# A change to a kernel

A Trainium2 kernel in Tile. Each change is traced through the code before it is run; then its result is given, and at the end why.

## The inputs

From the reference program:

~~~python
D_MODEL = 1024
BATCH = 1
SEQ = 512
DEPTH = 2
HEAD_DIM = 64
N_HEADS = D_MODEL // HEAD_DIM
MIX_WIDTH = N_HEADS * HEAD_DIM
NSA_HEADS = N_HEADS // 2
NSA_KV = 2
NSA_GROUP = NSA_HEADS // NSA_KV
FOX_HEADS = N_HEADS // 4
SB_HEADS = N_HEADS - NSA_HEADS - FOX_HEADS
ROPE_DIM = HEAD_DIM // 4
ROPE_THETA = 500000.0
CMP_LEN = 32
CMP_STRIDE = 16
CMP_HIDDEN = 2 * HEAD_DIM
SEL_LEN = 64
SEL_TOPN = 16
WINDOW = 512
FORCE_SCORE = 1.0e4
Q_BLOCK = 128
SEL_Q_BLOCK = 64
N_GROUPS = 4
EXPERTS_PER_GROUP = 8
N_EXPERTS = N_GROUPS * EXPERTS_PER_GROUP
EXPERT_TOPK = 2
D_EXPERT = D_MODEL // 2
MOE_CHUNK = 256
EPS = 1e-6
NEG = -1e30
KV_W = NSA_KV * HEAD_DIM
IN_SIZES = (NSA_HEADS * HEAD_DIM, KV_W, KV_W, KV_W, KV_W, KV_W, KV_W, NSA_HEADS * 3,
            FOX_HEADS * HEAD_DIM, FOX_HEADS * HEAD_DIM, FOX_HEADS * HEAD_DIM, FOX_HEADS,
            SB_HEADS * HEAD_DIM, SB_HEADS * HEAD_DIM, SB_HEADS * HEAD_DIM)
D_IN = sum(IN_SIZES)
_drawn_inputs = setup_inputs
def setup_inputs(seed: int = 0) -> dict:
    key = jax.random.key(seed)
    ks = jax.random.split(key, 24)
    L, D = DEPTH, D_MODEL
    def nrm(k, shape, s):
        return s * jax.random.normal(k, shape, jnp.float32)
    return {
        'x': nrm(ks[0], (BATCH, SEQ, D), 1.0),
        'c': nrm(ks[1], (BATCH, D), 1.0),
        'norm1_g': 1.0 + nrm(ks[2], (L, D), 0.02),
        'norm2_g': 1.0 + nrm(ks[3], (L, D), 0.02),
        'ada_w': nrm(ks[4], (L, D, 6 * D), 0.5 * D ** -0.5),
        'ada_b': nrm(ks[5], (L, 6 * D), 0.02),
        'w_in': nrm(ks[6], (L, D, D_IN), D ** -0.5),
        'b_forget': 2.0 + nrm(ks[7], (L, FOX_HEADS), 0.1),
        'cmp_pos_k': nrm(ks[8], (L, CMP_LEN, HEAD_DIM), 0.1),
        'cmp_w1_k': nrm(ks[9], (L, CMP_LEN * HEAD_DIM, CMP_HIDDEN), (CMP_LEN * HEAD_DIM) ** -0.5),
        'cmp_w2_k': nrm(ks[10], (L, CMP_HIDDEN, HEAD_DIM), CMP_HIDDEN ** -0.5),
        'cmp_pos_v': nrm(ks[11], (L, CMP_LEN, HEAD_DIM), 0.1),
        'cmp_w1_v': nrm(ks[12], (L, CMP_LEN * HEAD_DIM, CMP_HIDDEN), (CMP_LEN * HEAD_DIM) ** -0.5),
        'cmp_w2_v': nrm(ks[13], (L, CMP_HIDDEN, HEAD_DIM), CMP_HIDDEN ** -0.5),
        'out_norm_g': 1.0 + nrm(ks[14], (L, MIX_WIDTH), 0.02),
        'w_out': nrm(ks[15], (L, MIX_WIDTH, D), MIX_WIDTH ** -0.5),
        'router_group_w': nrm(ks[16], (L, D, N_GROUPS), D ** -0.5),
        'router_group_b': nrm(ks[17], (L, N_GROUPS), 0.01),
        'router_expert_w': nrm(ks[18], (L, D, N_EXPERTS), D ** -0.5),
        'router_expert_b': nrm(ks[19], (L, N_EXPERTS), 0.01),
        'expert_w1': nrm(ks[20], (L, N_EXPERTS, D, D_EXPERT), D ** -0.5),
        'expert_w3': nrm(ks[21], (L, N_EXPERTS, D, D_EXPERT), D ** -0.5),
        'expert_w2': nrm(ks[22], (L, N_EXPERTS, D_EXPERT, D), D_EXPERT ** -0.5),
        'final_g': 1.0 + nrm(ks[23], (D,), 0.02),
    }
def setup_inputs(seed=0):
    import zlib
    import numpy as np
    out = dict(_drawn_inputs(seed))
    spreads = {}
    factors = {'norm1_g': 4.274,
     'norm2_g': 3.572,
     'b_forget': 5.503,
     'cmp_pos_k': 8.0,
     'out_norm_g': 4.489,
     'router_group_b': 8.0,
     'router_expert_b': 7.085,
     'final_g': 2.903}
    for name, (base, spread) in spreads.items():
        noise = np.random.default_rng([zlib.crc32(name.encode()), seed]).standard_normal(out[name].shape)
        drawn = base * np.exp(spread * noise) if base else spread * noise
        out[name] = __import__('jax').numpy.asarray(drawn.astype(out[name].dtype))
    for name, factor in factors.items():
        out[name] = (out[name] * factor).astype(out[name].dtype)
    return out
~~~

## The kernel

This version passes the check below. Parts that the changes do not touch are left out, as marked.

~~~python
import math
from contextlib import ExitStack
import numpy as np
import concourse.bass as bass
import concourse.tile as tile
from concourse import mybir
from concourse.bass import ds
F32 = mybir.dt.float32
F32R = mybir.dt.float32r
BF = mybir.dt.bfloat16
I32 = mybir.dt.int32
AF = mybir.ActivationFunctionType
OP = mybir.AluOpType
AX = mybir.AxisListType.X
PSUM = bass.MemoryType.PSUM
D, S, L = 1024, 512, 2
NE, DE = 32, 512
EPS = 1e-6
NEG = -1e30
NK = D // 128
NT = S // 128
THETA = 500000.0
LOG_EXP = "natural_log_exp_and_others"
C_ID, C_SEL, C_PM, C_VALID, C_COS, C_SIN, C_CCOS, C_CSIN, C_TRI, C_IOTA, C_I16 = (
    0, 128, 129, 130, 131, 643, 1155, 1219, 1283, 1411, 1476)
C_ONE = C_TRI + 127
CF_W = 1492
B_ID, B_CAU, B_STR, B_CMP, B_LT, B_BLK, B_FOX, B_E32 = 0, 128, 256, 384, 512, 640, 768, 1280
CB_W = 1344
S_N1, S_N2, S_ON, S_RB, S_BF, S_PE, S_WR, S_W2K, S_W2V, S_ADA = (
    0, 8, 16, 24, 60, 64, 96, 384, 512, 576)
SM_W = 608
MOD = {"sh1": 0, "sc1": 1, "g1": 2, "sh2": 3, "sc2": 4, "g2": 5}
def constants():
# ... lines 35 to 39 left out
    def tables(pos):
        ang = pos.astype(np.float32)[None, :] * inv[d % 8].astype(np.float32)[:, None]
        c, s = np.cos(ang), np.sin(ang)
        c[d >= 16] = 1.0
        s[d < 8] *= -1
        s[d >= 16] = 0.0
        return c, s
    cf[:, C_COS:C_COS + 512], cf[:, C_SIN:C_SIN + 512] = tables(np.arange(512))
    end = np.tile(np.arange(32) * 16 + 31, 2)
    cf[:, C_CCOS:C_CCOS + 64], cf[:, C_CSIN:C_CSIN + 64] = tables(end)
    cf[:, C_TRI:C_TRI + 128] = p[:, None] <= p[None, :]
    cf[:, C_IOTA:C_IOTA + 65] = np.arange(65)
    cf[:, C_PM] = p % 64 + 1
    cf[::32, C_SEL] = 1.0
    cf[:, C_VALID] = p >= 31
    cf[:, C_I16:C_I16 + 16] = np.arange(16)
    cb = np.zeros((128, CB_W), np.float32)
    k = np.arange(128)
    cb[:, B_ID:B_ID + 128] = np.eye(128)
    cb[:, B_CAU:B_CAU + 128] = np.where(k[None, :] > p[:, None], NEG, 0.0)
    cb[:, B_STR:B_STR + 128] = np.where(k[None, :] >= p[:, None], NEG, 0.0)
    n = np.arange(32)
    for i in range(4):
        bad = (16 * n[None, :] + 31 > 128 * i + p[:, None]) | (n[None, :] == 31)
        cb[:, B_CMP + 32 * i:B_CMP + 32 * i + 32] = np.where(bad, NEG, 0.0)
    cb[:, B_LT:B_LT + 128] = p[:, None] < k[None, :]
    cb[:, B_BLK:B_BLK + 128] = ((p[:, None] // 64) == (k[None, :] // 64)) / 64.0
    for h in range(4):
        cb[h, B_FOX + 128 * h:B_FOX + 128 * h + 128] = 1.0
        cb[32 + h, B_FOX + 128 * h:B_FOX + 128 * h + 128] = 1.0
    e = np.arange(32)
    cb[e, B_E32 + e] = 1.0
    cb[e, B_E32 + 32 + (e ^ 1)] = 1.0
    return cf, cb
RING, RING2 = 3, 5
BUFS = {"L": 18, "W": 8, "P": 4, "o": 6, "us": 4}
SLOTS = {"ring": RING, "ring2": RING2}
ROT = [i ^ 8 if i < 16 else i for i in range(32)]
ADA = (0, 50)
UNITS = ("sb", "nsa", "fox")
class K:
    def __init__(self, ctx, tc, a, taps=None, layers=(0, 1), moe=True):
        self.ctx, self.tc, self.nc, self.a = ctx, tc, tc.nc, a
        self.taps = taps or {}
        self.layers, self.moe_on = layers, moe
        self.P = ctx.enter_context(tc.tile_pool(name="persist", bufs=1))
        self.free = {"ring": RING}
        self.pools = {"ring": ctx.enter_context(tc.tile_pool(name="ring", bufs=RING))}
        self.tiles, self.todo = {}, []
        self.pend = None
        self.flip = 0
        self.plan()
        self.run()
    def steps(self, l):
        first = l == self.layers[0]
        ada = [("ada", l, nm, c) for nm in ("g1", "sh2", "sc2", "g2") for c in range(2)]
        if first and len(self.layers) > 1:
            ada += [("ada", 1, nm, c) for nm in ("sh1", "sc1") for c in range(2)]
        st = [("ada", l, nm, c) for c in range(2) for nm in ("sc1", "sh1")] if first else []
        st += [("ln",), ("v", 2), ("qk", 6), ("qk", 7)]
        rest = self.order()
        at = [round(ADA[0] + (ADA[1] - ADA[0]) * i / len(ada)) for i in range(len(ada))]
        for i, x in enumerate(rest):
            st.append(x)
            while at and at[0] <= i:
                st.append(ada.pop(0))
                at.pop(0)
        return st + ada
    def order(self):
        nsa = lambda pr: [("nsa",)] * 8
        return ([("sb",)] * 9 + [("v", 0), ("qk", 2), ("qk", 3), ("qk", 0), ("cmp",), ("qk", 1), ("wo", (6, 7))]
                + nsa(0) + [("qk", 4)] + nsa(1) + [("qk", 5)] + nsa(2) + [("v", 1)] + nsa(3) + [("nsa",)]
                + [("fox",)] * 9 + [("wo", (0, 1)), ("router",), ("wo", (2, 3, 4)), ("wo", (5,))])
    def plan(self):
        a, t = self.a, self.todo
        for l in self.layers:
            for s in self.steps(l):
                if s[0] == "ada":
                    _, m, nm, c = s
                    col = MOD[nm] * 1024 + c * 512
                    for h in range(2):
                        src = a["ada_w"][m].rearrange("(k p) n -> p k n", p=128)[:, 4 * h:4 * h + 4, col:col + 512]
                        t.append((("ada", m, nm, c, h), src, [128, 4, 512]))
                elif s[0] == "qk":
                    t.append((("wqk", l, s[1]), a["wqk"][l, s[1]], [128, NK, 256]))
# ... lines 125 to 128 left out
                elif s[0] == "cmp":
                    for kv in "kv":
                        src = a["cmp_w1_" + kv][l].rearrange("(m p) n -> p m n", p=128)
                        t.append((("cmp", l, kv), src, [128, 16, 128]))
                elif s[0] == "wo":
                    for k in s[1]:
                        t.append((("wo", l, k), a["w_out"][l, 128 * k:128 * k + 128, :], [128, D]))
            if self.moe_on:
                for e in range(NE):
                    for h in range(2):
                        for w in ("w1", "w3"):
                            src = a["expert_" + w][l, e].rearrange("(k p) n -> p k n", p=128)[:, 4 * h:4 * h + 4, :]
                            t.append(((w, l, e, h), src, [128, 4, 512]))
                    for h in range(2):
                        src = a["expert_w2"][l, e].rearrange("(k p) n -> p k n", p=128)[:, 2 * h:2 * h + 2, :]
                        t.append((("w2", l, e, h), src, [128, 2, 1024]))
        self.next = 0
    def pump(self):
        while self.next < len(self.todo):
            key, src, shape = self.todo[self.next]
            own = key[0] in ("w1", "w2", "w3") and key[1] == self.layer
            pool = next((p for p, n in self.free.items() if n and (p == "ring" or own)), None)
            if pool is None:
                return
            self.next += 1
            self.free[pool] -= 1
            x = self.pools[pool].tile(shape, F32, name="ring_" + "_".join(map(str, key)), tag=pool, bufs=SLOTS[pool])
            self.nc.sync.dma_start(out=x, in_=src)
            self.tiles[key] = x, pool
    def get(self, *key):
        if key not in self.tiles:
            self.pump()
        return self.tiles[key][0]
    def done(self, *key):
        self.free[self.tiles.pop(key)[1]] += 1
        self.pump()
    def tap(self, name, ap):
        if name in self.taps:
            self.nc.sync.dma_start(out=self.taps[name], in_=ap)
    def ev(self, out, in_):
        self.flip ^= 1
        if self.flip:
            self.nc.scalar.copy(out, in_)
        else:
            self.nc.vector.tensor_copy(out, in_)
    def split(self, hi, lo, x, he=None, le=None):
        (he or self.nc.scalar.copy)(hi, x)
        (le or self.nc.vector).tensor_sub(lo, x, hi)
    def t4(self, tag, shape, dt, name):
        return (self.P if tag == "L" else self.M).tile(shape, dt, name=name, tag=tag, bufs=BUFS[tag])
    def bank(self, name="bank"):
        if self.nb == 8:
            tag = "up" if name == "up" else "b"
        else:
            tag = "T" if name in ("T", "Sc", "hn", "lg", "cmp_p", "cmp_q", "cmp_r") else "pj"
        return self.ps.tile([128, 512], F32, name=name, tag=tag, bufs={"b": 6, "up": 2, "T": 2, "pj": 2}[tag])
    def banks2(self, name):
        return self.ps.tile([128, 2, 512], F32, name=name, tag="S", bufs=2)
    def run(self):
# ... lines 188 to 190 left out
        self.cT = P.tile([128, NK], F32, name="cT")
        nc.gpsimd.dma_start(out=self.cT, in_=a["c"])
        self.x = P.tile([128, NT, D], F32, name="x")
        self.cf = P.tile([128, CF_W], F32, name="cf")
# ... lines 195 to 199 left out
        for l in self.layers:
            self.layer = l
            with ExitStack() as c:
                self.M = c.enter_context(self.tc.tile_pool(name=f"mix{l}", bufs=1, reuse_waits="tile"))
                self.ps = c.enter_context(self.tc.tile_pool(name=f"mps{l}", bufs=1, space=PSUM, reuse_waits="tile"))
                self.nb = 4
                self.mixer()
            if self.moe_on:
                with ExitStack() as c:
                    self.M = c.enter_context(self.tc.tile_pool(name=f"moe{l}", bufs=1, reuse_waits="tile"))
                    self.ps = c.enter_context(self.tc.tile_pool(name=f"eps{l}", bufs=1, space=PSUM, reuse_waits="tile"))
                    self.nb = 8
                    self.pools["ring2"], self.free["ring2"] = self.M, RING2
                    self.moe()
                    del self.pools["ring2"], self.free["ring2"]
        self.final()
    def consts(self):
        nc, P, a = self.nc, self.P, self.a
        self.ones_bf = P.tile([128, 128], BF, name="ones_bf")
        nc.vector.memset(self.ones_bf, 1.0)
        self.ident = self.cf[:, C_ID:C_ID + 128]
        self.eps = P.tile([128, 1], F32, name="eps")
        nc.vector.memset(self.eps, EPS)
        e = P.tile([128, NK], F32, name="silu_e")
        nc.scalar.activation(e, self.cT, AF.Exp, scale=-1.0)
        nc.vector.tensor_scalar_add(e, e, 1.0)
        nc.vector.reciprocal(e, e)
        nc.vector.tensor_mul(self.cT, self.cT, e)
    def late(self):
        nc, P, a = self.nc, self.P, self.a
        load = lambda out, in_: self.tc.keep_in_program_order(nc.gpsimd.dma_start(out=out, in_=in_))
        self.cbf = P.tile([128, B_BLK], BF, name="cbf")
        self.cr = P.tile([128, CB_W - B_BLK], F32R, name="cr")
        for o, out in ((0, self.cbf), (B_BLK, self.cr)):
            w = out.shape[1]
            cb = self.t4("L", [128, w], F32, "cb")
            load(cb, a["cb"][:, o:o + w])
            nc.vector.tensor_copy(out, cb)
# ... lines 238 to 240 left out
    def smalls(self, l, load=None):
        nc = self.nc
        load = load or nc.gpsimd.dma_start
        if l not in self.sm:
            self.sm[l] = self.P.tile([128, SM_W], F32, name=f"sm{l}")
            load(out=self.sm[l], in_=self.a["sm"][l])
            self.gr[l] = self.P.tile([128, 512], F32, name=f"gr{l}")
            for i in range(4):
                load(out=self.gr[l][32 * i:32 * i + 1, :], in_=self.a["adag"][l, i:i + 1, :])
            self.mods[l] = self.P.tile([128, 32], F32, name=f"mods{l}")
    def ada(self, l, nm, c):
        nc = self.nc
        self.ada_flush()
        s = self.M.tile([128, 512], F32, name="ada_s")
        one = self.cf[:, C_SEL:C_SEL + 1]
        if l == self.layers[0] and nm in ("sh1", "sc1"):
            p = self.bank("ada_p")
            for h in range(2):
                w = self.get("ada", l, nm, c, h)
                for j in range(4):
                    nc.tensor.matmul(p[32 * j:32 * j + 32, :], self.cT[:, 4 * h + j:4 * h + j + 1].to_broadcast([128, 32]),
                                     w[:, j, :], start=h == 0, stop=h == 1, skip_group_check=True,
                                     tile_position=(0, 32 * j))
                self.done("ada", l, nm, c, h)
            nc.scalar.copy(s, p)
# ... lines 266 to 280 left out
    def ada_flush(self):
        if self.pend:
            self.ada_sum(*self.pend)
            self.pend = None
    def ada_sum(self, l, nm, c, s, one):
        nc = self.nc
        q = self.bank("ada_q")
        if nm in ("g1", "g2"):
            i = 32 * ({"g1": 0, "g2": 2}[nm] + c)
            nc.tensor.matmul(q, one.to_broadcast([128, 128]), s, start=True, stop=True)
            r = self.gr[l][i:i + 1, :]
            nc.vector.tensor_add(r, r, q[i:i + 1, :])
            return
        i = {"sh1": 0, "sc1": 1, "sh2": 2, "sc2": 3}[nm]
        for j in range(4):
            nc.tensor.matmul(q[:, j:j + 1], s[:, 128 * j:128 * j + 128], one,
                             start=j == 0, stop=j == 3, skip_group_check=True)
        o = 8 * i + 4 * c
        m = self.mods[l][:, o:o + 4]
# ... lines 300 to 303 left out
    def gate_rows(self, l, g, out):
        for c in range(2):
            i = 32 * ({"g1": 0, "g2": 2}[g] + c)
            p = self.bank("gb_p")
            self.nc.tensor.matmul(p, self.cf[i:i + 1, C_SEL:C_SEL + 1].to_broadcast([1, 128]), self.gr[l][i:i + 1, :], start=True, stop=True,
                                  tile_position=(i, 0))
            if g == "g1":
                self.ev(out[:, 512 * c:512 * c + 512], p)
            else:
                for b in range(2):
                    self.ev(out[64 * b:64 * b + 64, b ^ c, :], p[64 * b:64 * b + 64, :])
    def rstd(self, t, junk, table=False):
        nc = self.nc
        ss = self.M.tile([128, 2], F32, name="ss", bufs=4)
        nc.scalar.activation(junk, self.x[:, t, :], AF.Square, accum_out=ss[:, 0:1])
        if table:
            self.tc.keep_in_program_order(nc.scalar.preload_act_table_set(LOG_EXP))
        nc.scalar.activation(ss[:, 1:2], ss[:, 0:1], AF.Ln, scale=1.0 / D, bias=self.eps)
        nc.scalar.activation(ss[:, 1:2], ss[:, 1:2], AF.Exp, scale=-0.5)
        return ss[:, 1:2]
    def add_to_x(self, p, t, c):
        x = self.x[:, t, 512 * c:512 * c + 512]
        self.nc.vector.tensor_add(x, x, p)
# ... lines 327 to 348 left out
    def ln1(self, l):
# ... lines 350 to 352 left out
        n1 = {}
        self.h = [self.t4("L", [128, 2, 512], F32R, f"h{k}") for k in range(NK)]
        def norm(pr):
            for t in (2 * pr, 2 * pr + 1):
                n1[t] = self.t4("P", [128, D], F32, "nrm")
                nc.vector.tensor_scalar_mul(n1[t], self.x[:, t, :], self.rstd(t, n1[t], t == 0))
        def turn(pr, kh):
# ... lines 360 to 365 left out
            for k in range(4):
                kk = 4 * kh + k
                f = self.us((128, 256))
                nc.vector.tensor_scalar(f, p[:, k, :], mods[:, 8 + kk:9 + kk], mods[:, kk:kk + 1], op0=OP.mult, op1=OP.add)
                h = self.h[kk]
                self.split(h[:, 0, r], h[:, 1, r], f, le=nc.gpsimd if k % 2 else nc.vector)
        for i in range(2):
# ... lines 373 to 378 left out
    def us(self, shape=(128, 512), dt=F32):
        return self.M.tile(list(shape), dt, name="us", bufs=BUFS["us"])
    def proj_qk(self, l, c):
        nc, M = self.nc, self.M
        w = self.get("wqk", l, c)
        kind = ("q", "q", "z", "k", "q", "k", "q", "k")[c]
        if kind == "z":
            self.Z = self.t4("L", [128, 4, 32, 8], F32, "Z")
        pre = self.banks2("pj2") if c >= 6 else None
        for s in range(2):
            parts = []
            for h in range(2):
                wh = self.t4("W", [128, 4, 128], F32R, "wh")
                wl = self.t4("W", [128, 4, 128], F32R, "wl")
                self.split(wh, wl, w[:, 4 * h:4 * h + 4, 128 * s:128 * s + 128], le=nc.gpsimd)
                parts.append((wh, wl))
# ... lines 395 to 400 left out
            if kind == "z":
                nc.scalar.copy(u.rearrange("p (q t) -> p q t", q=2), p.rearrange("p (t q) -> p q t", q=2))
                for g in range(2):
                    z = self.Z[:, 2 * s + g].rearrange("p n m -> p (n m)")
                    for q in range(2):
                        nc.sync.dma_start(out=z[64 * q:64 * q + 64], in_=u[64 * g:64 * g + 64, 256 * q:256 * q + 256])
                continue
            nc.scalar.activation(u, p, AF.Identity, scale=0.125 if kind == "q" else 1.0)
            if c < 4:
# ... lines 410 to 413 left out
                nc.vector.tensor_add(u, u, r)
            hl = self.t4("L", [128, 2, 512], F32R, f"{kind}{c}{s}")
            self.split(hl[:, 0, :], hl[:, 1, :], u)
            if kind == "q":
# ... lines 418 to 421 left out
    def proj_v(self, l, g):
        nc, M = self.nc, self.M
        W = 284 if g == 0 else 256
        if g == 0:
            v = M.tile([128, NT, W], F32, name="v0")
        else:
            v = self.t4("L", [128, NT, W], F32, f"v{g}")
        parts = []
        for h in range(2 if g == 0 else 1):
            w = self.get("wv", l, g, h)
            for j in range(0, w.shape[1], 2):
                wh = self.t4("W", [128, 2, W], F32R, "vh")
                wl = self.t4("W", [128, 2, W], F32R, "vl")
                self.split(wh, wl, w[:, j:j + 2, :], le=nc.gpsimd)
                parts.append((wh, wl))
# ... lines 437 to 452 left out
        if g == 0:
            self.gp1 = M.tile([128, NT, 24], F32, name="gp1")
# ... lines 455 to 458 left out
    def forget(self, l):
        nc, M = self.nc, self.M
        f = M.tile([128, NT, 4], F32, name="fx")
        nc.vector.tensor_add(f, self.V[0][:, :, 280:284], self.sm[l][:, None, S_BF:S_BF + 4].to_broadcast([128, NT, 4]))
        e = M.tile([128, NT, 4], F32, name="fe")
# ... lines 464 to 469 left out
        for t in range(NT):
            if t < NT - 1:
                n = 512 - 128 * (t + 1)
                nc.tensor.matmul(p[0:4, 128 * (t + 1):512], f[:, t, :], self.cf[:, C_ONE:C_ONE + 1].to_broadcast([128, n]),
                                 start=t == 0, stop=False, skip_group_check=True)
            nc.tensor.matmul(p[0:4, 128 * t:128 * t + 128], f[:, t, :], self.cf[:, C_TRI:C_TRI + 128],
                             start=False, stop=True, skip_group_check=True)
        self.fr = M.tile([128, 512], F32R, name="fr")
        nc.vector.memset(self.fr.bitcast(F32), 0.0)
# ... lines 479 to 481 left out
    def compress(self, l):
        nc, M, sm = self.nc, self.M, self.sm[l]
        X = [self.t4("L", [128, 4, 8, 32], F32, f"X{h}") for h in range(2)]
# ... lines 485 to 493 left out
        for m in range(8):
            for h in range(2):
                for c in range(4):
                    nc.tensor.matmul(p[32 * c:32 * c + 32, 0:128], X[h][:, c, m, :], w[c // 2][:, 8 * h + m, :],
                                     start=m == 0 and h == 0, stop=m == 7 and h == 1, skip_group_check=True,
                                     tile_position=(0, 32 * c))
        for kv in "kv":
            self.done("cmp", l, kv)
        e = M.tile([128, 128], F32, name="cmp_e", tag="cp", bufs=2)
# ... lines 503 to 508 left out
        h = M.tile([128, 128], F32, name="cmp_h", tag="cp", bufs=2)
# ... lines 510 to 513 left out
        r = self.bank("cmp_r")
        nc.tensor.matmul(r[:, 0:64], sm[:, S_W2K:S_W2K + 128], h[:, 0:64], start=True, stop=True)
        for g in range(2):
            nc.tensor.matmul(r[:, 64 + 64 * g:128 + 64 * g],
                             h4[:, g].rearrange("p a n -> p (a n)"),
                             sm[:, S_W2V:S_W2V + 64], start=False, stop=True, skip_group_check=True)
        u = M.tile([128, 64], F32, name="cmp_u")
        nc.scalar.copy(u, r[:, 0:64])
        self.cv = M.tile([128, 2, 64], F32, name="cv")
        nc.vector.tensor_copy(self.cv, r[:, 64:192].rearrange("p (g d) -> p g d", g=2))
        rot = M.tile([128, 64], F32, name="cmp_rot")
# ... lines 525 to 528 left out
        self.ck = M.tile([128, 2, 64], F32R, name="ck")
# ... lines 530 to 549 left out
    def transposed(self, p, i):
        pt = self.bank("T")
        n = 128 * (i + 1)
        for kt in range(i + 1):
            self.nc.tensor.transpose(pt[:, 128 * kt:128 * kt + 128], p[:, 128 * kt:128 * kt + 128], self.ident)
        o = self.M.tile([128, 512], F32, name="PT", bufs=4)
        self.ev(o[:, :n], pt[:, :n])
        return o
    def softmax(self, s, i, gate=None):
        nc, M = self.nc, self.M
        n = 128 * (i + 1)
        m = M.tile([128, 4], F32, name="sm_m", bufs=4)
        nc.vector.tensor_reduce(m[:, 0:2], s[:, :, :n], AX, OP.max, negate=True)
        p = self.t4("P", [128, 2, 512], F32, "Pm")
        for j in range(2):
            nc.scalar.activation(p[:, j, :n], s[:, j, :n], AF.Exp, bias=m[:, j:j + 1], accum_out=m[:, 2 + j:3 + j])
# ... lines 566 to 571 left out
    def units(self, us, score, out):
        pend = None
        for u in us:
            s = self.banks2("S")
            p = score(s, *u)
            if pend is not None:
                out(*pend)
            pend = (s, p) + u
            yield
        out(*pend)
    def weighted(self, s, p, i, v):
        pts = [self.transposed(p[:, b, :], i) for b in range(2)]
        for kt in range(i + 1):
            for b in range(2):
                self.nc.tensor.matmul(s[64 * b:64 * b + 64, 0, 0:128], v(kt, b), pts[b][:, 128 * kt:128 * kt + 128],
                                      start=kt == 0, stop=kt == i, skip_group_check=True, tile_position=(0, 64 * b))
        return s[:, 0, 0:128]
    def nsa(self, l):
        nc, M = self.nc, self.M
        cmp, o = {}, {}
        def score(s, pr, i, j):
            if pr % 2 == 0 and j == 0:
                cmp[i] = self.nsa_cmp(pr, i)
            self.scores(s, i, self.Q[pr // 2, pr % 2], self.Kt[3, j], B_CAU)
            g = 6 * pr + 1 + j
            return self.softmax(s, i, self.gp1[:, i, g:g + 4:3])
        def out(s, p, pr, i, j):
# ... lines 599 to 601 left out
            O = self.weighted(s, p, i, lambda kt, b: self.V[0][:, kt, 128 * j + 64 * b:128 * j + 64 * b + 64])
            if j == 0:
                for b in range(2):
                    h = 32 * (2 * (pr % 2) + b)
                    nc.tensor.matmul(O[64 * b:64 * b + 64, :], self.cv[h:h + 32, b, :], cmp[i][h:h + 32, :],
                                     start=False, stop=True, skip_group_check=True, tile_position=(h, 64 * b))
                nc.scalar.copy(c, O)
            else:
# ... lines 610 to 613 left out
    def nsa_cmp(self, pr, i):
        nc, M = self.nc, self.M
        s = self.bank("Sc")
        for b in range(2):
            q = self.Q[pr // 2, b]
            for j, (x, y) in enumerate(((0, 0), (0, 1), (1, 0))):
                nc.tensor.matmul(s[:, 64 * b:64 * b + 64], q[:, x, 128 * i:128 * i + 128], self.ck[:, y, :],
                                 start=b == 0 and j == 0, stop=False, skip_group_check=True)
        nc.tensor.matmul(s[:, :128], self.cbf[:, B_ID:B_ID + 128],
                         self.cbf[:, None, B_CMP + 32 * i:B_CMP + 32 * i + 32].to_broadcast([128, 4, 32]),
                         start=False, stop=True, skip_group_check=True)
        s3 = s[:, :128].rearrange("p (h n) -> p h n", h=4)
        m = M.tile([128, 8], F32, name="cm", bufs=2)
        nc.vector.tensor_reduce(m[:, 0:4], s3, AX, OP.max)
        p = M.tile([128, 4, 32], F32, name="cp", bufs=2)
# ... lines 629 to 638 left out
        o = M.tile([128, 128], F32, name="cpt", bufs=5)
        nc.vector.tensor_copy(o, t[:, :128])
        return o
    def pair_out(self, c):
        o = {}
        def out(s, p, pr, i):
            if i == 0:
                o[0] = self.o32()
            v = self.V[1 if c == 4 else 2]
            O = self.weighted(s, p, i, lambda kt, b: v[:, kt, 128 * pr + 64 * b:128 * pr + 64 * b + 64])
            self.nc.scalar.copy(o[0][:, 128 * i:128 * i + 128], O)
            if i == NT - 1:
                self.head_norm(o[0], c + pr)
        return out
    def fox(self, l):
        def score(s, pr, i):
            self.scores(s, i, self.Q[4, pr], self.Kt[5, pr], B_CAU, fox=2 * pr)
            return self.softmax(s, i)
        return self.units([(pr, i) for pr in range(2) for i in range(NT)], score, self.pair_out(4))
    def sb(self, l):
        nc = self.nc
        ones = self.cf[:, C_ONE:C_ONE + 1]
        def score(s, pr, i):
            n = 128 * (i + 1)
            self.scores(s, i, self.Q[6, pr], self.Kt[7, pr], B_STR)
            p = self.t4("P", [128, 2, 512], F32, "Pm")
            c = self.t4("P", [128, 2, 512], F32, "sbc")
            nc.scalar.activation(p[:, :, :n], s[:, :, :n], AF.Abs)
            nc.scalar.activation(p[:, :, :n], p[:, :, :n], AF.Exp, scale=-1.0)
# ... lines 668 to 676 left out
    def o32(self):
        return self.t4("o", [128, 512], F32, "o32")
    def head_norm(self, o, pr):
        nc, M = self.nc, self.M
        sq = M.tile([128, 512], F32, name="PT", bufs=4)
        nc.scalar.activation(sq, o, AF.Square)
        hl = self.t4("P", [128, 2, 512], F32R, "hilo")
        self.split(hl[:, 0, :], hl[:, 1, :], sq)
        p = self.bank("hn")
# ... lines 686 to 693 left out
    def out_proj(self, l, ks):
        nc = self.nc
        last = ks == (5,)
        if ks[0] == 6:
            self.gb = self.t4("L", [128, D], F32, "gb1")
            self.gate_rows(l, "g1", self.gb)
        oh, parts = {}, {}
        for k in ks:
            w = self.get("wo", l, k)
            nc.gpsimd.tensor_mul(w, w, self.gb)
            oh[k] = self.t4("L", [128, 2, 512], F32R, f"oh{k}")
            self.split(oh[k][:, 0, :], oh[k][:, 1, :], self.O[k])
        for c in range(2):
            for k in ks:
                parts[k, c] = self.t4("W", [128, 512], F32R, "woh"), self.t4("W", [128, 512], F32R, "wol")
                self.split(*parts[k, c], self.tiles["wo", l, k][0][:, 512 * c:512 * c + 512], le=nc.gpsimd)
            if not last:
# ... lines 711 to 723 left out
    def out_tile(self, t, c, oh, parts):
        nc = self.nc
        p = self.bank("po")
        for n, k in enumerate(oh):
            for i, (x, y) in enumerate(((0, 0), (1, 0), (0, 1))):
                nc.tensor.matmul(p, oh[k][:, x, 128 * t:128 * t + 128], parts[k, c][y], start=n == 0 and i == 0,
                                 stop=n == len(oh) - 1 and i == 2)
        self.add_to_x(p, t, c)
    def router(self, l):
        nc, sm, mods = self.nc, self.sm[l], self.mods[l]
        p = self.bank("rb")
        for k in range(NK):
            nc.tensor.matmul(p[:, :36], mods[:, 16 + k:17 + k].to_broadcast([128, 128]),
                             sm[:, S_WR + 36 * k:S_WR + 36 * k + 36], start=k == 0, stop=k == NK - 1)
        b = sm[:, S_RB:S_RB + 36]
        nc.vector.tensor_add(b, b, p[:, :36])
        w = sm[:, S_WR:S_WR + 288].rearrange("p (k c) -> p k c", k=NK)
        nc.vector.tensor_mul(w, w, mods[:, 24:32, None].to_broadcast([128, NK, 36]))
    def moe(self):
        l = self.layer
        self.route(l, self.lo)
        self.experts(l, self.nh, self.nl)
    def moe_in(self, t):
        nc, M, sm = self.nc, self.M, self.sm[self.layer]
        if t == 0:
            self.nh, self.nl = [], []
            self.lo = self.P.tile([128, NT, 36], F32, name="lo")
        x = self.x[:, t, :]
        nh, nl = self.t4("L", [128, D], F32R, f"nh{t}"), self.t4("L", [128, D], F32R, f"nl{t}")
        xt = self.t4("L", [128, NK, 128], F32, "xT")
        r = self.rstd(t, nh)
        p = self.banks2("xT_p")
        for h in range(2):
# ... lines 757 to 763 left out
        nc.vector.scalar_tensor_tensor(self.lo[:, t, :], p[:, :36], r, sm[:, S_RB:S_RB + 36], op0=OP.mult, op1=OP.add)
        nc.scalar.activation(nh, x, AF.Copy, scale=r)
        nc.vector.scalar_tensor_tensor(nl, x, r, nh, op0=OP.mult, op1=OP.subtract)
        self.nh.append(nh)
        self.nl.append(nl)
    def first(self, oh, d, n):
        nc = self.nc
        nc.vector.scalar_tensor_tensor(oh, d, 0.0, self.desc[:, None, :n].to_broadcast([128, NT, n]),
                                       op0=OP.is_equal, op1=OP.mult)
        c = self.M.tile([128, NT, 1], F32, name="fm", bufs=2)
        nc.vector.tensor_reduce(c, oh, AX, OP.max)
        nc.vector.tensor_tensor(oh, oh, c.to_broadcast([128, NT, n]), op=OP.is_equal)
    def less_max(self, out, x, n, m):
        self.nc.vector.tensor_reduce(m, x, AX, OP.max)
        self.nc.vector.tensor_sub(out, x, m.to_broadcast([128, NT, n]))
    def route(self, l, lo):
        nc, M, cf = self.nc, self.M, self.cf
        sc = lambda name, *shape: M.tile([128] + list(shape), F32, name=name)
# ... lines 782 to 799 left out
        sel = M.tile([128, NT, 32], BF, name="selb")
        nc.vector.tensor_add(sel, oh[0], oh[1])
        p = self.bank("rank")
        for t in range(NT):
            for u in range(t + 1):
                lhs = self.cbf[:, B_LT:B_LT + 128] if u == t else self.ones_bf
                nc.tensor.matmul(p[:, 32 * t:32 * t + 32], lhs, sel[:, u, :], start=t == 0, stop=u == t,
                                 skip_group_check=True)
        for u in range(NT):
            nc.tensor.matmul(p[:, 128:160], self.ones_bf, sel[:, u, :], start=False, stop=u == NT - 1,
                             skip_group_check=True)
        self.rank = sc("rankm", NT, 32)
        nc.vector.scalar_tensor_tensor(self.rank, p[:, :128].rearrange("p (t e) -> p t e", t=NT), 1.0, sel,
# ... lines 813 to 828 left out
    def places(self):
        nc, M = self.nc, self.M
        q = self.bank("rankT")
        for t in range(NT):
            nc.tensor.transpose(q[0:32, 128 * t:128 * t + 128], self.rank[:, t, :], self.ident)
        self.rankT = M.tile([32, 512], F32R, name="rankT")
        nc.vector.tensor_copy(self.rankT, q[0:32, :])
    def chunks(self):
        nc, M, cf, cnt = self.nc, self.M, self.cf, self.cnt
        sc = lambda name, *shape: M.tile([128] + list(shape), F32, name=name)
        thr = sc("thr", 7)
        nc.vector.tensor_scalar_mul(thr, cf[:, C_IOTA + 1:C_IOTA + 8], 64.0)
        gt = M.tile([128, 32, 7], F32, name="gt", tag="us", bufs=BUFS["us"])
        nc.vector.tensor_tensor(gt, cnt[:, :, None].to_broadcast([128, 32, 7]), thr[:, None, :].to_broadcast([128, 32, 7]),
                                op=OP.is_gt)
        ex = sc("ex", 32)
        nc.vector.tensor_reduce(ex, gt, AX, OP.add)
        end = sc("end", 32)
        one = sc("one", 32)
        nc.vector.memset(one, 1.0)
        nc.vector.tensor_tensor_scan(end, one, ex, 0.0, OP.mult, OP.add)
        le = M.tile([128, 16, 32], F32, name="le", tag="us", bufs=BUFS["us"])
        i16 = cf[:, C_I16:C_I16 + 16]
        nc.vector.tensor_tensor(le, end[:, None, :].to_broadcast([128, 16, 32]), i16[:, :, None].to_broadcast([128, 16, 32]),
                                op=OP.is_le)
        ce, cs = sc("ce", 16), sc("cs", 16)
        nc.vector.tensor_reduce(ce, le, AX, OP.add)
        nc.vector.tensor_mul(le, le, ex[:, None, :].to_broadcast([128, 16, 32]))
        nc.vector.tensor_reduce(cs, le, AX, OP.add)
        nc.vector.tensor_sub(cs, i16, cs)
        self.cbase = sc("cbase", 16)
        nc.vector.tensor_scalar(self.cbase, cs, 64.0, 65.0, op0=OP.mult, op1=OP.add)
        nc.vector.tensor_scalar_min(ce, ce, 31.0)
        self.ci = M.tile([128, 17], I32, name="ci")
        nc.vector.tensor_copy(self.ci[:, 0:16], ce)
        nc.vector.tensor_copy(self.ci[:, 16:17], end[:, 31:32])
    def experts(self, l, nh, nl):
        nc, M = self.nc, self.M
        mods = self.mods[l][:, 16:32]
        G, XE, SC, U, F, H, Y = {}, {}, {}, {}, {}, {}, {}
        def onehot(q):
            G[q] = self.t4("L", [128, NT, 4, 64], F32R, "G")
            for t in range(NT):
                nc.vector.tensor_tensor(G[q][:, t], self.rank[:, t, 4 * q:4 * q + 4, None].to_broadcast([128, 4, 64]),
                                        self.cf[:, None, C_IOTA + 1:C_IOTA + 65].to_broadcast([128, 4, 64]), op=OP.is_equal)
        def weights(q):
            p = self.bank("wc")
            for j in range(4):
                for t in range(NT):
                    nc.tensor.matmul(p[64:128, j:j + 1], G[q][:, t, j, :].bitcast(F32),
                                     self.wt[:, t, 4 * q + j:4 * q + j + 1], start=j == 0 and t == 0, stop=t == NT - 1,
                                     skip_group_check=True, tile_position=(0, 64))
            SC[q] = M.tile([128, 4], F32, name="wsc", bufs=2)
            nc.vector.memset(SC[q][0:64, :], 1.0)
            nc.vector.tensor_copy(SC[q][64:128, :], p[64:128, 0:4])
        def gather(q, i):
            if i == 0:
                XE[q] = [self.t4("L", [128, 4, 256], F32, "xeT") for _ in range(2)]
            p = self.bank("xg")
            for k in (2 * i, 2 * i + 1):
                r = p[:, 256 * (k % 2):256 * (k % 2) + 256]
                for t in range(NT):
                    for j, x in enumerate((nh, nl)):
                        nc.tensor.matmul(r, x[t][:, 128 * k:128 * k + 128], G[q][:, t].rearrange("p e s -> p (e s)"),
                                         start=t == 0 and j == 0, stop=t == NT - 1 and j == 1, skip_group_check=True)
                nc.scalar.activation(XE[q][k // 4][:, k % 4, :], r, AF.Identity, scale=mods[:, 8 + k:9 + k], bias=mods[:, k:k + 1])
        def up(e, hs=(0, 1)):
# ... lines 896 to 899 left out
            for h in hs:
                w = [self.get(x, l, e, h) for x in ("w1", "w3")]
                for kk in range(4):
                    k = 4 * h + kk
                    for b in range(2):
                        nc.tensor.matmul(p[64 * b:64 * b + 64, :], XE[q][k // 4][:, k % 4, 64 * j:64 * j + 64], w[b][:, kk, :],
                                         start=k == 0, stop=k == 7, skip_group_check=True, tile_position=(0, 64 * b))
                for x in ("w1", "w3"):
                    self.done(x, l, e, h)
            if 1 in hs:
                F[e] = M.tile([128, 512], F32, name="F", bufs=2)
                nc.scalar.activation(F[e], p, AF.Copy, scale=SC[q][:, j:j + 1])
        def act(e):
            p = self.bank("fT")
            for f in range(4):
                nc.tensor.transpose(p[:, 128 * f:128 * f + 128], F[e][:, 128 * f:128 * f + 128], self.ident)
            p3 = p.rearrange("p (f s) -> p f s", f=4)
            s = M.tile([128, 4, 64], F32, name="sil", bufs=2)
            nc.scalar.activation(s, p3[:, :, 0:64], AF.Silu)
            H[e] = M.tile([128, 4, 64], F32, name="hT", bufs=2)
            nc.vector.tensor_mul(H[e], s, p3[:, :, 64:128])
        def down(e):
            p = self.bank("down")
            pr, o = divmod(e, 2)
            if o == 0:
                Y[pr] = [self.t4("L", [128, 2, 512], F32R, nm) for nm in ("Yh", "Yl")]
            for h in range(2):
                w = self.get("w2", l, e, h)
                for ff in range(2):
                    f = 2 * h + ff
                    for b in range(2):
                        c = b ^ o
                        nc.tensor.matmul(p[64 * b:64 * b + 64, :], H[e][:, f, :], w[:, ff, 512 * c:512 * c + 512],
                                         start=f == 0, stop=f == 3, skip_group_check=True, tile_position=(0, 64 * b))
                self.done("w2", l, e, h)
            y = M.tile([128, 512], F32, name="us", bufs=BUFS["us"])
            nc.vector.tensor_mul(y, p, self.gb[:, o, :])
            for b in range(2):
                r, c = slice(64 * b, 64 * b + 64), b ^ o
                self.split(Y[pr][0][r, c, :], Y[pr][1][r, c, :], y[r, :])
        def scatter(pr):
            e = 2 * pr
            st = []
            for c in range(2):
                p = self.bank("sb")
                o = B_E32 - B_BLK + 32 * c + e
                w = M.tile([32, 2, 64], F32R, name="rsel", bufs=2)
                nc.vector.tensor_copy(w, self.cr[0:32, o:o + 2, None].to_broadcast([32, 2, 64]))
                nc.tensor.matmul(p, w.rearrange("p a b -> p (a b)"), self.rankT, start=True, stop=True)
                s = M.tile([128, 512], F32R, name="S", bufs=4)
                nc.vector.tensor_scalar(s, p, self.cf[:, C_PM:C_PM + 1], None, op0=OP.is_equal)
                st.append(s)
            for t in range(NT):
                for c in range(2):
                    p = self.bank("sc")
                    for j in range(2):
                        nc.tensor.matmul(p, st[c][:, 128 * t:128 * t + 128], Y[pr][j][:, c, :], start=j == 0, stop=j == 1)
                    self.add_to_x(p, t, c)
        onehot(0)
        for h in range(2):
            gather(0, 2 * h)
            gather(0, 2 * h + 1)
            if h:
                weights(0)
            up(0, (h,))
        for e in range(NE):
            q, j = divmod(e, 4)
            if e:
                up(e)
            if j == 0 and q < 7:
                onehot(q + 1)
            if e:
                down(e - 1)
            act(e)
            if q < 7:
                if j == 0:
                    weights(q + 1)
                gather(q + 1, j)
            if e == 0:
                self.places()
                self.gb = M.tile([128, 2, 512], F32, name="gb2")
                self.gate_rows(l, "g2", self.gb)
            if e == 3:
                self.chunks()
            if e >= 2 and e % 2 == 0:
                scatter(e // 2 - 1)
        down(NE - 1)
        scatter(NE // 2 - 1)
        self.overflow(l, nh, nl)
        self.tap("x2", self.x)
    def overflow(self, l, nh, nl):
        nc, M, a = self.nc, self.M, self.a
        mods = self.mods[l][:, 16:32]
        n = nc.values_load(self.ci[0:1, 16:17], min_val=0, max_val=15)
        with self.tc.For_i(0, n, 1) as i:
            e = nc.values_load(self.ci[0:1, ds(i, 1)], engines=[mybir.EngineType.SP, mybir.EngineType.DVE],
                               min_val=0, max_val=31)
            r = M.tile([128, NT, 2], F32, name="ov_r")
            nc.vector.tensor_scalar(r[:, :, 0:1], self.rank[:, :, ds(e, 1)], self.cbase[:, ds(i, 1)], None, op0=OP.subtract)
            nc.vector.tensor_copy(r[:, :, 1:2], self.wt[:, :, ds(e, 1)])
            G = self.t4("L", [128, NT, 2, 64], F32R, "ov_G")
            for t in range(NT):
                nc.vector.tensor_tensor(G[:, t], r[:, t, 0:1, None].to_broadcast([128, 2, 64]),
                                        self.cf[:, None, C_IOTA:C_IOTA + 64].to_broadcast([128, 2, 64]), op=OP.is_equal)
            p = self.bank("wc")
            for t in range(NT):
                nc.tensor.matmul(p[64:128, 0:1], G[:, t, 0, :].bitcast(F32), r[:, t, 1:2], start=t == 0, stop=t == NT - 1,
                                 tile_position=(0, 64))
            sc = M.tile([128, 4], F32, name="wsc", bufs=2)
            nc.vector.memset(sc[0:64, 0:1], 1.0)
            nc.vector.tensor_copy(sc[64:128, 0:1], p[64:128, 0:1])
            xe = M.tile([128, NK, 64], F32, name="ov_x", tag="F", bufs=2)
            for k in range(NK):
                p = self.bank("xg")
                for t in range(NT):
                    for j, x in enumerate((nh, nl)):
                        nc.tensor.matmul(p[:, 0:64], x[t][:, 128 * k:128 * k + 128], G[:, t, 0, :],
                                         start=t == 0 and j == 0, stop=t == NT - 1 and j == 1)
                nc.scalar.activation(xe[:, k, :], p[:, 0:64], AF.Identity, scale=mods[:, 8 + k:9 + k], bias=mods[:, k:k + 1])
            p = self.bank("up")
            for h in range(2):
                for b, x in enumerate(("expert_w1", "expert_w3")):
                    w = M.tile([128, 4, 512], F32, name="ov_w", tag="ring2", bufs=RING2)
                    src = a[x][l][ds(e, 1)].rearrange("o (k p) n -> p (o k) n", p=128)
                    nc.sync.dma_start(out=w, in_=src[:, 4 * h:4 * h + 4, :])
                    for kk in range(4):
                        k = 4 * h + kk
                        nc.tensor.matmul(p[64 * b:64 * b + 64, :], xe[:, k, :], w[:, kk, :], start=k == 0, stop=k == 7,
                                         skip_group_check=True, tile_position=(0, 64 * b))
            f = M.tile([128, 512], F32, name="F", bufs=2)
            nc.scalar.activation(f, p, AF.Copy, scale=sc[:, 0:1])
            p = self.bank("fT")
            for k in range(4):
                nc.tensor.transpose(p[:, 128 * k:128 * k + 128], f[:, 128 * k:128 * k + 128], self.ident)
            p3 = p.rearrange("p (f s) -> p f s", f=4)
            s = M.tile([128, 4, 64], F32, name="sil", bufs=2)
            nc.scalar.activation(s, p3[:, :, 0:64], AF.Silu)
            hT = M.tile([128, 4, 64], F32, name="hT", bufs=2)
            nc.vector.tensor_mul(hT, s, p3[:, :, 64:128])
            p = self.bank("down")
            for h in range(2):
                w = M.tile([128, 2, 1024], F32, name="ov_w", tag="ring2", bufs=RING2)
                src = a["expert_w2"][l][ds(e, 1)].rearrange("o (k p) n -> p (o k) n", p=128)
                nc.sync.dma_start(out=w, in_=src[:, 2 * h:2 * h + 2, :])
                for ff in range(2):
                    k = 2 * h + ff
                    for b in range(2):
                        nc.tensor.matmul(p[64 * b:64 * b + 64, :], hT[:, k, :], w[:, ff, 512 * b:512 * b + 512],
                                         start=k == 0, stop=k == 3, skip_group_check=True, tile_position=(0, 64 * b))
            y = M.tile([128, 512], F32, name="ov_y", tag="F", bufs=2)
            nc.vector.tensor_mul(y, p, self.gb[:, 0, :])
            p = self.bank("ST")
            for t in range(NT):
                nc.tensor.transpose(p[:, 128 * t:128 * t + 128], G[:, t].rearrange("p a s -> p (a s)").bitcast(F32), self.ident)
            st = M.tile([128, 512], F32, name="ov_st", tag="us", bufs=BUFS["us"])
            nc.vector.tensor_copy(st, p)
            for t in range(NT):
                for c in range(2):
                    r = slice(64 * c, 64 * c + 64)
                    p = self.bank("sc")
                    nc.tensor.matmul(p, st[r, 128 * t:128 * t + 128], y[r, :], start=True, stop=True, tile_position=(64 * c, 0))
                    self.add_to_x(p, t, c)
    def final(self):
        nc = self.nc
        with self.tc.tile_pool(name="fin", bufs=1, reuse_waits="tile") as self.M:
            fg = self.M.tile([128, D], F32, name="fg")
            nc.gpsimd.dma_start(out=fg, in_=self.a["fg"])
            for t in range(NT):
                o = self.M.tile([128, D], F32, name="fo", bufs=4)
                r = self.rstd(t, o, t == 0)
                nc.vector.scalar_tensor_tensor(o, self.x[:, t, :], r, fg, op0=OP.mult, op1=OP.mult)
                nc.sync.dma_start(out=self.a["out"][128 * t:128 * t + 128, :], in_=o)
def layout(i):
    g = {k: np.asarray(v) for k, v in i.items()}
    cf, cb = constants()
    r = {"x": g["x"].reshape(S, D), "c": np.ascontiguousarray(g["c"].reshape(NK, 128).T), "cf": cf, "cb": cb}
    for n in ("ada_w", "expert_w1", "expert_w3", "expert_w2", "cmp_w1_k", "cmp_w1_v"):
        r[n] = g[n]
    w = g["w_in"].reshape(L, NK, 128, -1)
    o = np.cumsum([0, 512, 128, 128, 128, 128, 128, 128, 24, 256, 256, 256, 4, 256, 256, 256])
    qa, kc, vc, ks, vs, kw, vw, ga, qb, kb, vb, fb, qc, kcc, vcc = [w[..., o[j]:o[j + 1]] for j in range(15)]
    pairs = lambda v, ax: np.ascontiguousarray(np.swapaxes(
        v.reshape(v.shape[:ax] + (2, 4, v.shape[ax] // 8) + v.shape[ax + 1:]), ax, ax + 1)).reshape(v.shape)
    qa, ga = pairs(qa, 3), pairs(ga, 3)
    r["w_out"] = np.concatenate([pairs(g["w_out"][:, :512], 1), g["w_out"][:, 512:]], axis=1)
    on = np.concatenate([pairs(g["out_norm_g"][:, :512], 1), g["out_norm_g"][:, 512:]], axis=1)
    qk = np.concatenate([qa, kc, vc, ks, kw, qb, kb, qc, kcc], axis=-1)
    r["wqk"] = np.ascontiguousarray(qk.reshape(L, NK, 128, 8, 256).transpose(0, 3, 2, 1, 4))
# ... lines 1088 to 1106 left out
def kernel(**inputs):
# ... lines 1108 to 1111 left out
    for name, v in layout(inputs).items():
        arrays["in_" + name] = v
        args[name] = nc.dram_tensor("in_" + name, v.shape, F32, kind="ExternalInput").ap()
    args["out"] = nc.dram_tensor("out_x", (S, D), F32, kind="ExternalOutput").ap()
# ... lines 1116 to 1120 left out
~~~

## The check

Each version is built for the chip and then run in the instruction-level simulator with its race detector on. The run must end, and the outputs must be finite and agree with the reference within bounds. A version can fail by a data race, a semaphore race, a deadlock, NaN or inf, wrong values, a read of memory that it has not written, or a refusal by the build. The simulator fills memory that was never written with NaN and refuses most reads of bytes that still belong to an earlier tile. Tile gives a tile its slot at its first write; tiles of one tag take their slots in the order in which the code first writes them, while other ready work may be reordered; a deadlock over slots is found when the kernel is built. The race detector takes semaphore waits and drains, with what follows from them, as order. Queue order serves between TensorE's matmuls and transposes, except in the row-tile case below; on another engine it does not order a compute instruction's write after an earlier compute instruction's read, whatever the distance. It also counts as data races, when nothing orders them, two engines on one PSUM bank and 32-partition quadrant, reads included; two matmuls from different row tiles of one tiling mode into one bank and quadrant; and two Pool instructions in which different Q7 cores both read or both write the same 16 partitions, the cores being counted from each operand's start partition. A wait on an engine's compute instruction covers its earlier compute instructions. Most reads of SBUF or PSUM bytes last written under another tensor's name are refused, padding included.

## Change 1, to the kernel above

~~~diff
--- before.py
+++ after.py
@@ -76,6 +76,7 @@
 SLOTS = {"ring": RING, "ring2": RING2}
 ROT = [i ^ 8 if i < 16 else i for i in range(32)]
 ADA = (0, 50)
+OV = 28
 UNITS = ("sb", "nsa", "fox")
 class K:
     def __init__(self, ctx, tc, a, taps=None, layers=(0, 1), moe=True):
@@ -983,13 +984,15 @@
                 self.chunks()
             if e >= 2 and e % 2 == 0:
                 scatter(e // 2 - 1)
+            if e == OV:
+                self.overflow(l, nh, nl)
         down(NE - 1)
         scatter(NE // 2 - 1)
-        self.overflow(l, nh, nl)
         self.tap("x2", self.x)
     def overflow(self, l, nh, nl):
         nc, M, a = self.nc, self.M, self.a
         mods = self.mods[l][:, 16:32]
+        ovw = [self.t4("L", [128, 2, 512], F32, "ov_w") for _ in range(2)]
         n = nc.values_load(self.ci[0:1, 16:17], min_val=0, max_val=15)
         with self.tc.For_i(0, n, 1) as i:
             e = nc.values_load(self.ci[0:1, ds(i, 1)], engines=[mybir.EngineType.SP, mybir.EngineType.DVE],
@@ -997,7 +1000,7 @@
             r = M.tile([128, NT, 2], F32, name="ov_r")
             nc.vector.tensor_scalar(r[:, :, 0:1], self.rank[:, :, ds(e, 1)], self.cbase[:, ds(i, 1)], None, op0=OP.subtract)
             nc.vector.tensor_copy(r[:, :, 1:2], self.wt[:, :, ds(e, 1)])
-            G = self.t4("L", [128, NT, 2, 64], F32R, "ov_G")
+            G = M.tile([128, NT, 2, 64], F32R, name="ov_G", tag="S", bufs=4)
             for t in range(NT):
                 nc.vector.tensor_tensor(G[:, t], r[:, t, 0:1, None].to_broadcast([128, 2, 64]),
                                         self.cf[:, None, C_IOTA:C_IOTA + 64].to_broadcast([128, 2, 64]), op=OP.is_equal)
@@ -1017,13 +1020,13 @@
                                          start=t == 0 and j == 0, stop=t == NT - 1 and j == 1)
                 nc.scalar.activation(xe[:, k, :], p[:, 0:64], AF.Identity, scale=mods[:, 8 + k:9 + k], bias=mods[:, k:k + 1])
             p = self.bank("up")
-            for h in range(2):
+            for h in range(4):
                 for b, x in enumerate(("expert_w1", "expert_w3")):
-                    w = M.tile([128, 4, 512], F32, name="ov_w", tag="ring2", bufs=RING2)
+                    w = ovw[b]
                     src = a[x][l][ds(e, 1)].rearrange("o (k p) n -> p (o k) n", p=128)
-                    nc.sync.dma_start(out=w, in_=src[:, 4 * h:4 * h + 4, :])
-                    for kk in range(4):
-                        k = 4 * h + kk
+                    nc.sync.dma_start(out=w, in_=src[:, 2 * h:2 * h + 2, :])
+                    for kk in range(2):
+                        k = 2 * h + kk
                         nc.tensor.matmul(p[64 * b:64 * b + 64, :], xe[:, k, :], w[:, kk, :], start=k == 0, stop=k == 7,
                                          skip_group_check=True, tile_position=(0, 64 * b))
             f = M.tile([128, 512], F32, name="F", bufs=2)
@@ -1037,15 +1040,13 @@
             hT = M.tile([128, 4, 64], F32, name="hT", bufs=2)
             nc.vector.tensor_mul(hT, s, p3[:, :, 64:128])
             p = self.bank("down")
-            for h in range(2):
-                w = M.tile([128, 2, 1024], F32, name="ov_w", tag="ring2", bufs=RING2)
+            for k in range(4):
+                w = ovw[k % 2].rearrange("p a b -> p (a b)")[:, None, :]
                 src = a["expert_w2"][l][ds(e, 1)].rearrange("o (k p) n -> p (o k) n", p=128)
-                nc.sync.dma_start(out=w, in_=src[:, 2 * h:2 * h + 2, :])
-                for ff in range(2):
-                    k = 2 * h + ff
-                    for b in range(2):
-                        nc.tensor.matmul(p[64 * b:64 * b + 64, :], hT[:, k, :], w[:, ff, 512 * b:512 * b + 512],
-                                         start=k == 0, stop=k == 3, skip_group_check=True, tile_position=(0, 64 * b))
+                nc.sync.dma_start(out=w, in_=src[:, k:k + 1, :])
+                for b in range(2):
+                    nc.tensor.matmul(p[64 * b:64 * b + 64, :], hT[:, k, :], w[:, 0, 512 * b:512 * b + 512],
+                                     start=k == 0, stop=k == 3, skip_group_check=True, tile_position=(0, 64 * b))
             y = M.tile([128, 512], F32, name="ov_y", tag="F", bufs=2)
             nc.vector.tensor_mul(y, p, self.gb[:, 0, :])
             p = self.bank("ST")
~~~

### Trace

1. The hunks, in order.
- `OV = 28`: new constant.
- `experts`: `self.overflow(l, nh, nl)` moves from after the last `scatter` into trip `e == 28`, after `scatter(13)`. It touches the SBUF tags "L", "F", "S", "us", "wsc", "sil", "hT", "ov_r", the PSUM tags "b" (6) and "up" (2), and `self.x`.
- `ovw`: two [128, 2, 512] fp32 tiles of tag "L" (persist pool, 18 slots), created before `For_i`.
- `G` moves from tag "L" to tag "S" (4 slots), shape [128, 4, 2, 64] F32R.
- Up projection: 4 loads of 2 k-slices into `ovw[b]`, no longer tag "ring2".
- Down projection: 4 loads of one [128, 1, 1024] slice into `ovw[k % 2]`.

2. Are the indices right? Up: h = 0..3 and kk = 0..1 give k = 0,1 / 2,3 / 4,5 / 6,7. The source `src[:, 2h:2h+2, :]` is [128, 2, 512], the shape of `ovw[b]`. With `start=k == 0`, b = 0 starts on partitions 0:64 and b = 1 on 64:128. The Trainium skill, "PSUM — Partial Sum Buffer", states that a first matmul clears bits only in the quadrants it writes, so the two groups are independent. Down: expert_w2 is [512, 1024], so `src` is [128, 4, 1024] and `src[:, k:k+1, :]` is [128, 1, 1024]. The contiguous view of `ovw` holds 1024 fp32 per partition. All four k are covered, and the sums equal the old ones.

3. Reuse of `ovw` inside the body. The DMA at h = 1 rewrites `ovw[0]`, which the matmuls with k = 0,1 read. Both are accesses to one tile, and Tile tracks write-after-read on a tile and emits the semaphore. The down load at k = 0 into `ovw[0]` follows the up matmuls k = 6,7 in the same way. Every matmul read of `ovw` has a load of those same bytes before it in the same trip, so a zero-trip loop reads nothing unwritten.

4. Does the arithmetic survive the move? The overflow reads `ci` and `cbase` (written at e == 3), `gb` (e == 0), `rank`, `wt`, `nh`, `nl` and `mods`. None of the printed lines rewrites these after e == 3, and none is derived again from `self.x`. `add_to_x` is read-modify-write on `self.x` from VectorE under Tile's tracking. Only the summation order changes.

5. Tag "L" at the call site, 18 slots.
- `nh` and `nl`: 8 tiles. In the pipeline they are last read by `gather(7, 3)` at e == 27, and the overflow now reads them at e == 28.
- `G[7]`: last read in `gather(7, 3)`, so dead.
- `XE[7]`: 2 tiles, live until `up(31)`.
- `XE[6]`: dead after `up(27)`.
- `Y[13]`: written by `down(26)` and `down(27)`, dead after `scatter(13)`.
- `Y[14]`: first written in `down(28)` at e == 29.

The live count is 8 + 2 + 2 (`ovw`) = 12 of 18. Earlier trips held 8 + 2 G + 4 XE + 4 Y = 18, which agrees with `BUFS["L"]`. After the loop: XE[7], Y[14], Y[15] and at most `ovw` and `nh`/`nl`, which is 2 + 4 + 2 + 8 = 16. The tile size is 4 KiB, the same as `nh`. No shortage appears here.

6. Tag "F", 2 slots. `F[28]` is written in `up(28)` and last read by the transposes of `act(28)`, both before the loop; `F[27]` died in `act(27)`. In the body `xe` takes slot 1 and `f` takes slot 2. `y` needs a slot once `xe` is finished at the up matmuls and `f` at the "fT" transposes. `F[29]` comes after the loop. Both slots are free on entry.

7. Tag "hT", 2 slots: is a tile carried across the loop? `act(28)` writes `H[28]`, and `down(28)` reads it at e == 29, after the loop. It holds one slot throughout. `H[27]` was last read by `down(27)` at e == 28, before `act(28)`. The body's `hT = M.tile([128, 4, 64], F32, name="hT", bufs=2)` needs one slot, which `H[27]` has given up. Within a trip it is written by `tensor_mul(hT, s, ...)` and read by the down matmuls. `H[29]` is written at e == 29 in `act(29)`, after the loop. Peak use is 2 of 2, with no cycle. If the pool handed slots round in order, the sequence H[27], H[28], body hT, H[29] would put H[29] on H[28]'s slot. `down(28)` is written before `act(29)` and depends on nothing in it, so that order resolves too.

8. Tag "wsc", 2 slots. `SC[7]` is written by `weights(7)` at e == 24 and read by `up(28)` to `up(31)`, so it is live across the loop. `SC[6]` was last read in `up(27)`. The body's `sc` takes the slot of `SC[6]`; taken in order (SC[6], SC[7], sc) it lands on the same one. No further "wsc" tile is made, since `weights` stops at q < 7. The fit is exact.

9. Tags "S", "us", "sil".
- `G` is 4·2·64·4 = 2048 bytes, equal to the [128, 512] F32R tile "S", so nothing grows. The two `st` tiles of `scatter(13)` are finished before the loop. All four `G[:, t]` are written before the first read.
- "us": the `y` of `down(27)` is consumed by its splits.
- "sil": consumed in `act(28)`.

10. PSUM. Each printed "b" bank is read within the function that takes it. The "up" bank of `up(28)` is evacuated by `activation(F[e], p, ...)`. Its allocation lies in lines 896 to 899, which are left out. The body's last pair, row tiles (0, 0) and (64, 0), takes a new `bank("sc")` for each c, unchanged.

11. The weight rings. At e == 28, `pump` has issued loads for `w2` of expert 28 and the tiles of expert 29, filling up to 3 + 5 slots that stay live across the loop. The old body took "ring2" tiles, which would have had no free slot here. The new body names neither ring: both `tag="ring2"` lines are removed. Prefetch DMAs issued before the loop on the sync queue need slots freed by `up(28)` and `down(27)`, which both precede the loop. Those DMAs may still be in flight on entry. Their readers after the loop rely on Tile's waits across a loop that resets semaphores at its back edge. How that is lowered the Trainium skill does not say; the dependence itself is a tracked tile access. The two `values_load` registers per layer are the same in number as before.

12. Weighing. Every tag the body uses has a free slot on entry, with "hT" and "wsc" at 2 of 2. The riskiest new access is the body's first write to `hT` while `H[28]` is held, closed by `down(e - 1)` standing before `act(e)` in trip 28. Next is the reload of `ovw`, closed by Tile's tracking of one tile. The remaining exposure is a slot deadlock or refusal over tiles and DMAs that span the dynamic loop, which no printed line forces. The forecast is a pass.

Verdict before the run: it passes the check (chance of passing: 70 in 100).

### Result

The version passed the check.

## Why change 1 passed

A near version deadlocked:

~~~text
DeadlockException: Deadlock detected!
Tile rsel_7834 (needed by I-7835, InstTensorCopy from kernel.py::948) is waiting for a slot of tag 'rsel' (without tag= or offset=, a tile's tag is its name) of pool 'moe0' (bufs=2); all of that tag's slots are held by rsel_7724, rsel_7730.
Tile ov_w_7518 (needed by I-7397, BassTileLoopBlock from kernel.py::996) is waiting for a slot of tag 'L' of pool 'persist' (bufs=18); only 10 of that tag's slots are held (by nh0_4072, nh1_4112, nh2_4152, nh3_4182, nl0_4073, nl1_4113, nl2_4153, nl3_4183, xeT_6949, xeT_6950), but this control-flow block can't start until as many are free as its body uses.
[cut]
~~~

From that version to this one:

~~~diff
--- before.py
+++ after.py
@@ -993,4 +993,5 @@
         nc, M, a = self.nc, self.M, self.a
         mods = self.mods[l][:, 16:32]
+        ovw = [self.t4("L", [128, 2, 512], F32, "ov_w") for _ in range(2)]
         n = nc.values_load(self.ci[0:1, 16:17], min_val=0, max_val=15)
         with self.tc.For_i(0, n, 1) as i:
@@ -1022,5 +1023,5 @@
             for h in range(4):
                 for b, x in enumerate(("expert_w1", "expert_w3")):
-                    w = self.t4("L", [128, 2, 512], F32, "ov_w")
+                    w = ovw[b]
                     src = a[x][l][ds(e, 1)].rearrange("o (k p) n -> p (o k) n", p=128)
                     nc.sync.dma_start(out=w, in_=src[:, 2 * h:2 * h + 2, :])
@@ -1041,5 +1042,5 @@
             p = self.bank("down")
             for k in range(4):
-                w = self.t4("L", [128, 1, D], F32, "ov_w")
+                w = ovw[k % 2].rearrange("p a b -> p (a b)")[:, None, :]
                 src = a["expert_w2"][l][ds(e, 1)].rearrange("o (k p) n -> p (o k) n", p=128)
                 nc.sync.dma_start(out=w, in_=src[:, k:k + 1, :])
~~~

The weak place was tag "L" at the entry of `For_i`. The deciding rule comes from the near version's message: a control-flow block "can't start until as many are free as its body uses".

At `e == OV`, 10 of the 18 slots are held: four `nh`, four `nl` and two `xeT`. That leaves 8. The near version called `self.t4("L", ..., "ov_w")` inside the body, 4 × 2 times for the up weights and 4 times for the down weights, 12 tiles in all. The `nh` and `nl` tiles are read in the body and `XE[7]` by `up(29)` to `up(31)` after it, so no slot can come free first, and `ov_w_7518` waits for ever. The `rsel` wait is likely a consequence of the blocked loop.

The line `ovw = [self.t4("L", [128, 2, 512], F32, "ov_w") for _ in range(2)]`, with `w = ovw[b]` and `ovw[k % 2]`, cuts the demand to 2 tiles, 12 of 18 in total.

The original body took one "L" tile and ran after the last `scatter`. The demand is likely capped at `bufs`, since tag "F" passes with three tiles on two slots, both free on entry. Behaviour on the chip: not run.

The trace in hindsight. Step 5 decided it: 8 + 2 held matches the message's 10. It counted the two shared `ovw` tiles but did not say that sharing them is what lets the loop start. Step 12 summed up with "a free slot on entry", weaker than the message's rule, and ranked `hT` riskiest.

Step 5 is false in "8 + 2 G + 4 XE + 4 Y = 18". `G[q]` is last read before `onehot(q + 1)`, and `Y[pr]` is scattered before `Y[pr + 1]` is written, so program order needs 8 + 1 + 4 + 2 = 15.

Step 7 guessed at slot order; step 10 rested on left-out lines. The pass settles step 11's doubt about prefetched tiles spanning the loop, for the simulator and these inputs only; how many trips the loop ran is not shown.

To carry over. When a `For_i` block is moved into the middle of a pipeline, count for each tag the `tile()` calls made in its body, likely no more than `bufs`, add tiles made before the loop but first written in it, and compare the sum with the slots free on entry. Slots held by tiles that are read in the loop, or after it by work that cannot run ahead of it, do not count as free. One free slot at a time is not enough.
